# A change to a kernel

A Trainium2 kernel in raw Bass. Each change is traced through the code before it is run; then its result is given, and at the end why.

## The inputs

From the reference program:

~~~python
D_MODEL = 1024
BATCH = 1
SEQ = 2048
DEPTH = 1
N_META = 16
MLA_HEADS = 4
QK_NOPE_DIM = 128
QK_ROPE_DIM = 64
QK_HEAD_DIM = QK_NOPE_DIM + QK_ROPE_DIM
V_HEAD_DIM = 128
Q_LORA_RANK = 256
KV_LORA_RANK = 256
ROPE_THETA = 10000.0
Q_BLOCK = 128
DN_HEADS = 4
DN_HEAD_DIM = 128
DN_WIDTH = DN_HEADS * DN_HEAD_DIM
DN_CONV_WIDTH = 4
DN_CHUNK = 64
MIX_WIDTH = MLA_HEADS * V_HEAD_DIM + DN_WIDTH
IN_COLS = Q_LORA_RANK + KV_LORA_RANK + QK_ROPE_DIM + 3 * DN_WIDTH + DN_WIDTH + 2 * DN_HEADS
D_FF = 2816
FFN_CONV_WIDTH = 3
NORM_EPS = 1e-6
kernel_name = "hymba_mla_gdn_convglu_layer"
_drawn_inputs = setup_inputs
def setup_inputs(seed: int = 0) -> dict:
    key = jax.random.key(seed)
    ks = jax.random.split(key, 26)
    f32 = jnp.float32
    nrm = lambda k, shape, scale: jax.random.normal(k, shape, f32) * scale
    gain = lambda k, shape: 1.0 + 0.02 * jax.random.normal(k, shape, f32)
    Ld = DEPTH
    dt = jnp.exp(jax.random.uniform(ks[14], (Ld, DN_HEADS), f32, math.log(1e-3), math.log(1e-1)))
    return {
        "x": nrm(ks[0], (BATCH, SEQ, D_MODEL), 1.0),
        "meta_tokens": nrm(ks[1], (N_META, D_MODEL), 1.0),
        "attn_norm_w": gain(ks[2], (Ld, D_MODEL)),
        "w_in": nrm(ks[3], (Ld, D_MODEL, IN_COLS), D_MODEL ** -0.5),
        "q_a_norm_w": gain(ks[4], (Ld, Q_LORA_RANK)),
        "w_q_b": nrm(ks[5], (Ld, Q_LORA_RANK, MLA_HEADS * QK_HEAD_DIM), Q_LORA_RANK ** -0.5),
        "kv_a_norm_w": gain(ks[6], (Ld, KV_LORA_RANK)),
        "w_kv_b": nrm(ks[7], (Ld, KV_LORA_RANK, MLA_HEADS * (QK_NOPE_DIM + V_HEAD_DIM)), KV_LORA_RANK ** -0.5),
        "q_norm_w": gain(ks[8], (Ld, QK_HEAD_DIM)),
        "k_norm_w": gain(ks[9], (Ld, QK_HEAD_DIM)),
        "mla_out_norm_w": gain(ks[10], (Ld, V_HEAD_DIM)),
        "dn_conv_w": nrm(ks[11], (Ld, DN_CONV_WIDTH, 3 * DN_WIDTH), DN_CONV_WIDTH ** -0.5),
        "dn_A_log": jnp.log(jax.random.uniform(ks[12], (Ld, DN_HEADS), f32, 1.0, 16.0)),
        "dn_dt_bias": dt + jnp.log(-jnp.expm1(-dt)),
        "dn_out_norm_w": gain(ks[13], (Ld, DN_HEAD_DIM)),
        "w_out": nrm(ks[15], (Ld, MIX_WIDTH, D_MODEL), MIX_WIDTH ** -0.5),
        "ffn_norm_w": gain(ks[16], (Ld, D_MODEL)),
        "w_gate": nrm(ks[17], (Ld, D_MODEL, D_FF), D_MODEL ** -0.5),
        "w_up": nrm(ks[18], (Ld, D_MODEL, D_FF), D_MODEL ** -0.5),
        "ffn_conv_w": nrm(ks[19], (Ld, FFN_CONV_WIDTH, D_FF), FFN_CONV_WIDTH ** -0.5),
        "ffn_conv_b": nrm(ks[20], (Ld, D_FF), 0.01),
        "w_down": nrm(ks[21], (Ld, D_FF, D_MODEL), D_FF ** -0.5),
    }
def setup_inputs(seed=0):
    import zlib
    import numpy as np
    out = dict(_drawn_inputs(seed))
    spreads = {}
    factors = {'q_a_norm_w': 4.972,
     'kv_a_norm_w': 2.909,
     'q_norm_w': 4.541,
     'k_norm_w': 4.69,
     'mla_out_norm_w': 11.256,
     'dn_out_norm_w': 21.721,
     'ffn_norm_w': 4.694,
     'ffn_conv_b': 27.318}
    for name, (base, spread) in spreads.items():
        noise = np.random.default_rng([zlib.crc32(name.encode()), seed]).standard_normal(out[name].shape)
        drawn = base * np.exp(spread * noise) if base else spread * noise
        out[name] = __import__('jax').numpy.asarray(drawn.astype(out[name].dtype))
    for name, factor in factors.items():
        out[name] = (out[name] * factor).astype(out[name].dtype)
    return out
~~~

## The kernel

This version passes the check below. Parts that the changes do not touch are left out, as marked.

~~~python
import collections
from contextlib import ExitStack
import numpy as np
import concourse.bass as bass
from concourse import mybir
F32 = mybir.dt.float32
F32R = mybir.dt.float32r
ALU = mybir.AluOpType
ACT = mybir.ActivationFunctionType
AX = mybir.AxisListType
P = 128
SEQ = 2048
# ... lines 13 to 18 left out
HEADS = 4
NOPE, ROPE, VD = 128, 64, 128
# ... lines 21 to 23 left out
DNW = 512
CHUNK = 64
DN_PAD = (-N_META) % CHUNK
CHUNKS = (DN_PAD + L) // CHUNK
# ... lines 28 to 42 left out
    def step(t, nxt, prev):
        if nxt is not None and front:
            front(*nxt)
        if mid:
            mid(*t)
        if prev is not None and back:
            back(*prev)
# ... lines 50 to 61 left out
def steps(eng, n, *parts):
    first, last = min(o for o, _ in parts), max(o for o, _ in parts)
# ... lines 64 to 81 left out
    def sb(self, name, shape, dt=F32):
        return self.ctx.enter_context(self.nc.sbuf_tensor(f"{self.stage}_{name}", shape, dt, side=self.side))
    def ps(self, name, shape, dt=F32):
        return self.ctx.enter_context(self.nc.psum_tensor(f"{self.stage}_{name}", shape, dt))
    def sem(self, name):
        self.made.append(self.nc.alloc_semaphore(f"{self.stage}_{name}"))
        return self.made[-1]
    def sems(self, name, n=2):
        return [self.sem(f"{name}{i}") for i in range(n)]
# ... lines 91 to 100 left out
def stage_project(nc, A, S):
    with ExitStack() as ctx:
# ... lines 103 to 131 left out
        def _(sp):
# ... lines 133 to 143 left out
            sp.dma_start(gain[:, :], A["attn_norm_w"][0:1, :].to_broadcast([P, D])).then_inc(consts, 16)
# ... lines 145 to 163 left out
        def _(pool):
# ... lines 165 to 191 left out
            for n, name in enumerate(("q_a_norm_w", "kv_a_norm_w")):
                pool.dma_start(S["q_lat_gain"][:, n * LORA:(n + 1) * LORA],
                               A[name][0:1, :].to_broadcast([P, LORA])).then_inc(S["q_consts"], 16)
            for n, name in enumerate(("q_norm_w", "k_norm_w")):
                pool.dma_start(S["q_nope_gain"][:, n:n + 1], A[name][0, 0:NOPE].unsqueeze(1)).then_inc(S["q_consts"], 16)
                pool.dma_start(S["q_rope_gain"][:, n, :], A[name][0:1, NOPE:QK].to_broadcast([P, ROPE])).then_inc(S["q_consts"], 16)
# ... lines 198 to 325 left out
def stage_qkv(nc, A, S):
    with ExitStack() as ctx:
# ... lines 328 to 344 left out
        kv = [r.sb(f"kv{i}", [P, HEADS, NOPE + VD]) for i in range(2)]
# ... lines 346 to 369 left out
        squares_made, sums, sums_all, roots_made, inverses = (
            r.sems(x) for x in ("squares_made", "sums", "sums_all", "roots_made", "inverses"))
# ... lines 372 to 374 left out
        turned, qx_ready, kx_ready, stored, v_stored = r.sems("turned"), r.sems("qx_ready"), r.sems("kx_ready"), r.sems("stored"), r.sems("v_stored")
# ... lines 376 to 378 left out
        def _(sp):
# ... lines 380 to 387 left out
            def store_values(t, s, u):
                sp.wait_ge(kv_out[s], u + 1)
                sp.dma_start(S["v"][:, t * P:t * P + P, :].rearrange("h p d -> p h d"), kv[s][:, :, NOPE:]).then_inc(v_stored[s], 16)
            def store(t, s, u):
# ... lines 392 to 394 left out
                for x, to in ((qx, S["qT"]), (kx, S["kT"])):
                    sp.dma_start(to[:, 0:NOPE, cols].rearrange("h d t -> d h t"), x[s][:, 0:4, :]).then_inc(stored[s], 16)
                    for odd in range(2):
                        rows = slice(odd * ROPE, odd * ROPE + ROPE)
                        heads = to.rearrange("(g o) d t -> o g d t", o=2)[odd]
                        sp.dma_start(heads[:, NOPE:QK, cols].rearrange("g d t -> d g t"),
                                     x[s][rows, 4:6, :]).then_inc(stored[s], 16)
# ... lines 402 to 411 left out
            for s in range(2):
                sp.wait_ge(stored[s], 96 * ((TILES + 1 - s) // 2))
# ... lines 414 to 448 left out
        def _(act):
# ... lines 450 to 473 left out
            def heads(t, s, u):
# ... lines 475 to 482 left out
                act.activation(kv[s][:, :, :].rearrange("p h d -> p (h d)"), pKV[:, :], ACT.Copy).then_inc(kv_out[s], 1)
            def squares(t, s, u):
                act.wait_ge(q_out[s], u + 1)
                if t:
                    act.wait_ge(sums[1 - s], u + s)
                act.activation(junk[:, :], q[s][:, :, :].rearrange("p h d -> p (h d)"), ACT.Square)
                act.wait_ge(kv_out[s], u + 1)
                act.activation(junk_k[:, :, :], kv[s][:, :, 0:NOPE], ACT.Square).then_inc(squares_made[s], 1)
# ... lines 491 to 494 left out
            def out(t, s, u):
                act.wait_ge(turned[s], u + 1)
                if u:
                    act.wait_ge(stored[s], 96 * u)
# ... lines 499 to 506 left out
        def _(dve):
# ... lines 508 to 533 left out
            def heads(t, s, u):
# ... lines 535 to 538 left out
                dve.tensor_reduce(hs[s][:, 0, 4:8], junk_k[:, :, :], AX.X, ALU.add).then_inc(sums[s], 1)
                dve.wait_ge(sums[s], u + 1)
                dve.wait_ge(lat_sum[s], u + 1)
                dve.tensor_scalar(hs[s][:, 0, 4:8], hs[s][:, 0, 4:8], kss[t % KPE_RING][:, :], None, ALU.add).then_inc(sums_all[s], 1)
            def scale(t, s, u):
# ... lines 544 to 551 left out
                dve.tensor_tensor(kn[s][:, :, :], kv[s][:, :, 0:NOPE],
                                  hs[s][:, 2, 4:8].unsqueeze(2).to_broadcast([P, HEADS, NOPE]), ALU.mult).then_inc(k_scaled[s], 1)
            def out_nope(t, s, u):
                dve.wait_ge(turned[s], u + 1)
                if u:
                    dve.wait_ge(stored[s], 96 * u)
# ... lines 558 to 605 left out
def plain(n, *parts):
    first, last = min(o for o, _ in parts), max(o for o, _ in parts)
    for t in range(-last, n - first):
        for o, part in parts:
            if 0 <= t + o < n:
                part(t + o, (t + o) % 2, (t + o) // 2)
# ... lines 612 to 640 stand in the diff
    sums, turned, stored = r.sem("sums"), r.sem("turned"), r.sem("stored")
    def load(pool):
        assert DN_PAD + N_META == CHUNK
        pool.wait_ge(cleared, 1)
        rows = S["tok"][:, TOKW - 2 * HEADS:TOKW]
        for hh in range(2):
            pool.dma_start(ab[hh * C2:hh * C2 + C2, 1:CHUNKS, :],
                          rows[N_META:L, :].rearrange("(c i) e -> i c e", i=CHUNK)).then_inc(loaded, 16)
            pool.dma_start(ab[hh * C2 + DN_PAD:hh * C2 + C2, 0, :], rows[0:N_META, :]).then_inc(loaded, 16)
        pool.dma_start(bias[:, :], A["dn_dt_bias"][0:1, :].to_broadcast([P, HEADS])).then_inc(loaded, 16)
        pool.dma_start(a_log[:, :], A["dn_A_log"][0:1, :].to_broadcast([P, HEADS])).then_inc(loaded, 16)
    def finished(act):
        act.wait_ge(stored, 16)
# ... lines 654 to 657 left out
    def masks_made(pool):
        n = [1]
        def step(ins):
            n[0] += 1
            ins.then_inc(pool_step, 1)
        def keep(ap, pattern, base, mult, fill=0.0, op=ALU.is_ge):
            pool.wait_ge(pool_step, n[0])
# ... lines 665 to 677 stand in the diff
        act.wait_ge(chain_v, 1)
        act.activation(xabs[:, :, :], x[:, :, :], ACT.Abs).then_inc(chain_a, 1)
        act.wait_ge(chain_a, 1)
        act.activation(e1[:, :, :], xabs[:, :, :], ACT.Exp, scale=-1.0).then_inc(chain_a, 1)
        act.wait_ge(chain_a, 2)
        act.wait_ge(cleared, 1)
        act.activation(l1[:, :, :], e1[:, :, :], ACT.Ln, bias=ones[:, :])
        act.activation(eb[:, :, :], ab[:, :, HEADS:], ACT.Exp, scale=-1.0)
        act.activation(a_exp[:, :], a_log[:, :], ACT.Exp).then_inc(chain_a, 1)
    def sums_out(act):
        act.wait_ge(sums, 1)
        act.activation(gc[:, :, :].rearrange("p c g -> p (c g)"), pA[:, 0:W], ACT.Copy).then_inc(chain_a, 1)
        act.activation(gl[:, :, :].rearrange("p c g -> p (c g)"), pA[:, W:2 * W], ACT.Copy)
        for hh in range(2):
            o = act.activation(egl[:, :, :, hh].rearrange("p c g -> p (c g)"), pB[:, hh * W:(hh + 1) * W], ACT.Exp)
        o.then_inc(chain_a, 1)
    def ends(act):
# ... lines 695 to 704 stand in the diff
            n[0] += 1
            ins.then_inc(chain_v, 1)
            if wait:
                dve.wait_ge(chain_v, n[0])
        dve.wait_ge(loaded, 96)
        dve.tensor_scalar(x[:, :, HEADS:], ab[:, :, HEADS:], -1.0, None, ALU.mult)
        step(dve.tensor_tensor(x[:, :, 0:HEADS], ab[:, :, 0:HEADS],
                               bias[:, :].unsqueeze(1).to_broadcast([P, NC, HEADS]), ALU.add))
        dve.wait_ge(chain_a, 3)
        step(dve.scalar_tensor_tensor(out=sp_[:, :, :], in0=x[:, :, :], scalar=0.0, in1=l1[:, :, :],
                                      op0=ALU.max, op1=ALU.add))
        step(dve.tensor_tensor(g4[:, :, :], sp_[:, :, 0:HEADS],
                               a_exp[:, :].unsqueeze(1).to_broadcast([P, NC, HEADS]), ALU.mult))
        step(dve.tensor_scalar(eb1[:, :, :], eb[:, :, :], 1.0, None, ALU.add))
        step(dve.reciprocal(beta4[:, :, :], eb1[:, :, :]))
        dve.wait_ge(masks, 1)
        for hh in range(2):
            rows = HALVES[hh]
            dve.tensor_scalar(g[rows, 0:CHUNKS, :], g4[rows, 0:CHUNKS, hh::2], -1.0, None, ALU.mult)
            o = dve.tensor_copy(sc[rows, BETA, :, :], beta4[rows, :, hh::2])
        step(o)
        for hh in range(2):
            o = dve.memset(g[hh * C2:hh * C2 + 32, 0, :], 0.0)
        step(o)
        for hh in range(2):
            o = dve.memset(g[hh * C2 + 32:hh * C2 + DN_PAD, 0, :], 0.0)
        step(o)
        dve.wait_ge(chain_a, 5)
        step(dve.tensor_tensor(gd[:, :, :], gl[:, :, :], gc[:, :, :], ALU.subtract))
        for hh in range(2):
            rows = HALVES[hh]
            o = dve.tensor_tensor(sc[rows, GLB, :, :], gc[rows, :, :], sp_[rows, :, HEADS + hh::2], ALU.subtract)
        step(o)
        step(dve.tensor_scalar(sc[:, NGC, :, :], gc[:, :, :], -1.0, Q_LOG, ALU.mult, ALU.add))
        dve.wait_ge(chain_a, 6)
        step(dve.tensor_copy(g4[:, 0, 0:1], sc[:, ED, 0, 0:1]))
    def products(pe):
# ... lines 742 to 751 stand in the diff
    def bank_free(pe):
        pe.wait_ge(chain_a, 7)
    return load, cleared_made, masks_made, decays, sums_out, ends, vectors, products, turn, finished, bank_free
def delta_masks(r, pool, S):
# ... lines 756 to 758 left out
    def step(ins):
        n[0] += 1
        ins.then_inc(pool_step, 1)
    def settle():
        pool.wait_ge(pool_step, n[0])
    def keep(ap, pattern, base, mult, op, fill):
        settle()
        step(pool.affine_select(out=ap, in_=ap, compare_op=op, fill=fill, base=base, pattern=pattern,
                                channel_multiplier=mult))
    def halves(to, of):
        settle()
        for hh in range(2):
# ... lines 771 to 794 left out
def stage_conv(nc, A, S):
    with ExitStack() as ctx:
        r = Room(nc, ctx, "cv")
        MT, TAPS = CV_MT, CV_TAPS
        NG, CG = 2, 3
        N = L // (NG * CG)
        YW = DT * P
        TURNED = 2 * DNW // P
        u_hi, w_raw, taps_in = S["cv_u_hi"], S["cv_w_raw"], S["cv_taps_in"]
        u_lo = r.sb("u_lo", [P, KD, L], F32R)
        w_hi = [r.sb(f"w_hi{i}", [P, KD, P], F32R) for i in range(2)]
        w_lo = [r.sb(f"w_lo{i}", [P, KD, P], F32R) for i in range(2)]
# ... lines 807 to 813 stand in the diff
        consts, id_made, taps_turned, zeroed = S["cv_consts"], S["id_made"], r.sem("taps_turned"), r.sem("zeroed")
        taps_ready, hi_loaded, lo_loaded = r.sem("taps_ready"), S["cv_hi_loaded"], r.sems("lo_loaded", NG)
        w_loaded, w_half, w_ready = S["cv_w_loaded"], r.sems("w_half"), r.sems("w_ready")
# ... lines 817 to 823 stand in the diff
        NQ = len(QUADS)
        ACT_QUADS, DVE_QUADS = (NQ + 1) // 2, NQ // 2
# ... lines 826 to 831 stand in the diff
        @block.sync
        def _(sp):
            for g in range(NG):
# ... lines 835 to 837 left out
            def load(t, s, u):
                if t < 2:
                    return
                sp.wait_ge(w_ready[s], u)
# ... lines 842 to 848 stand in the diff
            def store_turned(t, s, u):
                if t < TURNED:
# ... lines 851 to 859 stand in the diff
            gates_load(pool)
            gates_masks(pool)
            pool.memset(raw[:, 0:TAPS - 1], 0.0).then_inc(zeroed, 1)
            for s in range(2):
                pool.memset(y[s][:, 0:DN_PAD], 0.0).then_inc(zeroed, 1)
                pool.memset(y[s][:, DN_PAD + L:YW], 0.0).then_inc(zeroed, 1)
# ... lines 866 to 868 left out
        def _(act):
# ... lines 870 to 882 left out
            def silu(t, s, u):
                if t == MT - 1:
                    for g in range(NG):
# ... lines 886 to 891 stand in the diff
            def copy(q):
                blocks = QUADS[q][1]
                def run(t, s, u):
                    if t >= TURNED:
                        return
                    if t and q == 0:
                        act.wait_ge(stored, 16 * t)
                    act.wait_ge(turned[s], turns_of(t) + q + 1)
                    if q == NQ - 1:
                        act.wait_ge(out_dve, DVE_QUADS * (t + 1))
                    act.activation(ob[:, int(blocks[0]):int(blocks[-1]) + 1, :], pT[q % 2][:, 0:len(blocks), :],
                                   ACT.Copy).then_inc(out_act, 1)
# ... lines 904 to 909 left out
            plain(MT, (-2, copy(4)), (1, split), (-1, silu), (0, gates_part(gates_decays)), (0, out(0)),
# ... lines 911 to 913 left out
        def _(dve):
            dve.wait_ge(taps_turned, 1)
            dve.tensor_copy(taps[:, :], pT[0][:, 0, 0:TAPS * MT]).then_inc(taps_ready, 1)
# ... lines 917 to 920 left out
            def convolve(t, s, u):
# ... lines 922 to 928 left out
                if y_stores_of(t):
                    dve.wait_ge(y_stored[s], y_stores_of(t))
# ... lines 931 to 955 left out
            def out(q):
                blocks = QUADS[q][1]
                def run(t, s, u):
                    if t >= TURNED:
                        return
                    if t and q == 1:
                        dve.wait_ge(stored, 16 * t)
                    dve.wait_ge(turned[s], turns_of(t) + q + 1)
                    dve.tensor_copy(ob[:, int(blocks[0]):int(blocks[-1]) + 1, :], pT[q % 2][:, 0:len(blocks), :]).then_inc(out_dve, 1)
# ... lines 965 to 970 left out
        def _(pe):
            pe.wait_ge(id_made, 2)
            pe.wait_ge(consts, 16)
            pe.transpose(pT[0][:, 0, 0:TAPS * MT], taps_in[:, :], ident[0:TAPS * MT, 0:TAPS * MT]).then_inc(taps_turned, 1)
# ... lines 975 to 994 left out
            def turn(q):
                blocks = QUADS[q][1]
                def run(t, s, u):
                    if t >= TURNED:
                        return
                    if q == 0:
                        pe.wait_ge(active[s], u + 1)
# ... lines 1002 to 1005 left out
                    if q % 2 == 0:
                        if ACT_QUADS * t + q // 2:
                            pe.wait_ge(out_act, ACT_QUADS * t + q // 2)
                    elif DVE_QUADS * t + q // 2:
                        pe.wait_ge(out_dve, DVE_QUADS * t + q // 2)
# ... lines 1011 to 1029 left out
CV_MT, CV_TAPS = 3 * DNW // P, 4
# ... lines 1031 to 1034 left out
DT = -(-CHUNKS // 2)
UNITS = 4
NC = 2 * DT
GLB, NGC, ED, BETA = range(4)
KINDS = 4
C2 = P // 2
HALVES = (slice(0, C2), slice(C2, P))
Q_LOG = -0.5 * float(np.log(P))
def stage_delta(nc, A, S):
    with ExitStack() as ctx:
        r = Room(nc, ctx, "dn")
        UH = UNITS * C2
        STEPS = LEVELS - 1
# ... lines 1048 to 1057 stand in the diff
        lg = [r.sb(f"lg{i}", [P, 2 * UNITS]) for i in range(2)]
        rr = [r.sb(f"rr{i}", [P, 2 * UNITS]) for i in range(2)]
        scs = [r.sb(f"scs{i}", [P, 3, UNITS]) for i in range(2)]
        kscale = [r.sb(f"kscale{i}", [P, UNITS]) for i in range(2)]
        qscale = [r.sb(f"qscale{i}", [P, UNITS]) for i in range(2)]
        offs = [r.sb(f"offs{i}", [P, 2, UNITS, C2]) for i in range(2)]
        dec = r.sb("dec", [P, 2, UNITS, C2])
# ... lines 1065 to 1067 left out
        nn = r.sb("nn", [P, 2, UNITS, C2])
        xx = [r.sb(f"xx{i}", [P, UNITS, 2, C2]) for i in range(2)]
        nt = [r.sb(f"nt{i}", [P, STEPS, UNITS, C2]) for i in range(2)]
        pr = r.sb("pr", [P, UNITS, C2])
        qt = [r.sb(f"qt{i}", [P, UNITS, 2, C2]) for i in range(2)]
        qk = [r.sb(f"qk{i}", [P, UNITS, C2]) for i in range(2)]
        kd = [r.sb(f"kd{i}", [P, UNITS, P]) for i in range(2)]
        wt = [r.sb(f"wt{i}", [P, 2, UNITS, C2]) for i in range(2)]
# ... lines 1076 to 1079 left out
        pK = r.ps("pK", [P, UNITS, 2, C2])
        pB = r.ps("pB", [P, 512])
        pX = [r.ps(f"pX{i}", [P, 512]) for i in range(2)]
        pS = [r.ps(f"pS{i}", [P, 4, P]) for i in range(2)]
        pU = r.ps("pU", [P, UNITS, P])
        pW = r.ps("pW", [P, 512])
# ... lines 1086 to 1092 stand in the diff
        late_ready, scaled, kk, n_ready, qk_ready = (r.sems(x) for x in ("late_ready", "scaled", "kk", "n_ready", "qk_ready"))
        bt_done, bt_out, x_part, x0_ready, x1_ready, nt_ready = (
            r.sems(x) for x in ("bt_done", "bt_out", "x_part", "x0_ready", "x1_ready", "nt_ready"))
        p_done, p_out, q_done, x_step = (r.sems(x) for x in ("p_done", "p_out", "q_done", "x_step"))
        u_done, w_done, u_out, w_out = (r.sems(x) for x in ("u_done", "w_done", "u_out", "w_out"))
        ws, v_ready, ks, s_ready, o_done, o_out, stored = (
            r.sems(x) for x in ("ws", "v_ready", "ks", "s_ready", "o_done", "o_out", "stored"))
        block = ctx.enter_context(nc.Block())
        def load_rows(queue, t):
            rows = S["dtok"][t * P:t * P + P, :].rearrange("(c t) (e h d) -> h t c e d", c=2, h=2, d=P)
            for hh in range(2):
                for c in range(2):
                    queue.dma_start(kv[t % LOADS][HALVES[hh], c, :, :], rows[hh, :, c]).then_inc(loaded[t % LOADS], 16)
# ... lines 1106 to 1118 stand in the diff
                                 g_rows[:, HALVES[hh]].unsqueeze(0).to_broadcast([C2, UNITS, C2])).then_inc(loaded[t % LOADS], 16)
                sp.dma_start(gall[t % LOADS][:, :, :].rearrange("p u n -> p (u n)"),
                             g_rows.rearrange("u n -> (u n)").unsqueeze(0).to_broadcast([P, UNITS * P])).then_inc(loaded[t % LOADS], 16)
            def load_attention(t, s, u):
                if t in (4, 5):
# ... lines 1124 to 1127 left out
                    for half in HALVES:
                        sp.dma_start(f(S["at_qr_lo"][n][half, :]), S["qT"][h, NOPE:QK, cols]).then_inc(S["at_q_loaded"][n], 16)
                if 6 <= t < 6 + AT_GROUPS:
# ... lines 1131 to 1133 left out
                    for half in HALVES:
# ... lines 1135 to 1145 left out
            def store(c):
                def run(t, s, u):
                    sp.wait_ge(o_out[c], t + 1)
                    rows = S["o_dn"][bass.ds(t * P + c * CHUNK, CHUNK), :].rearrange("t (g h d) -> h t g d", h=2, d=P)
                    for hh in range(2):
                        sp.dma_start(rows[hh], osb[c][HALVES[hh], :, :]).then_inc(stored[c], 16)
                return run
            plain(DT, (LOADS, load), (-1, store(0)), (-1, store(1)), (0, load_attention))
            for c in range(2):
                sp.wait_ge(stored[c], 32 * DT)
        @block.gpsimd
        def _(pool):
            pool.memset(st[0][:, :, :], 0.0).then_inc(state_clear, 1)
# ... lines 1159 to 1161 left out
            def offsets(t, s, u):
                pool.wait_ge(loaded[t % LOADS], 128 * (t // LOADS + 1))
# ... lines 1164 to 1185 left out
            def scale(t, s, u):
# ... lines 1187 to 1193 left out
                pool.tensor_tensor(kbg[s][:, :, :].rearrange("p (c g) d -> p c g d", c=2), kv[t % LOADS][:, :, 0:2, :],
                                   kscale[s][:, :].rearrange("p (c g) -> p c g", c=2).unsqueeze(3).to_broadcast([P, 2, 2, P]),
                                   ALU.mult).then_inc(scaled[s], 1)
            def start(half, t, s, u, ready):
                pool.tensor_tensor(xx[s][:, :, half, :], nn[:, half, :, :],
                                   level_of[0][:, :].unsqueeze(1).to_broadcast([P, UNITS, C2]), ALU.mult).then_inc(x_part[half], 1)
                pool.wait_ge(x_part[half], t + 1)
                pool.tensor_tensor(xx[s][:, :, half, :], xx[s][:, :, half, :],
                                   ident[:, :].unsqueeze(1).to_broadcast([P, UNITS, C2]), ALU.add).then_inc(ready[s], 1)
# ... lines 1203 to 1205 left out
            def levels(t, s, u):
                pool.wait_ge(bt_out[s], u + 1)
                for lv in range(1, LEVELS):
                    pool.tensor_tensor(nt[s][:, lv - 1, :, :], nn[:, 1, :, :],
                                       level_of[lv][:, :].unsqueeze(1).to_broadcast([P, UNITS, C2]),
                                       ALU.mult).then_inc(nt_ready[s], 1)
                    if lv == 1:
                        start(1, t, s, u, x1_ready)
# ... lines 1214 to 1220 stand in the diff
                act.wait_ge(sums[1 - s], u + s)
                act.activation(sqk[:, :, :].rearrange("p (c g) d -> p c g d", c=2), kv[t % LOADS][:, :, 0:2, :], ACT.Square)
                act.activation(sqq[:, :, :, :], kqT[t % LOADS][:, HEADS:, :].rearrange("p m (c i) -> p c m i", c=2),
                               ACT.Square).then_inc(squared[s], 1)
            def inverse(t, s, u):
                act.wait_ge(sums[s], u + 1)
# ... lines 1227 to 1244 left out
            def row_decay(t, s, u):
                act.wait_ge(loaded[t % LOADS], 128 * (t // LOADS + 1))
                act.wait_ge(late_ready[1 - s], u + s)
                act.activation(egr[:, :, :], gall[t % LOADS][:, :, :], ACT.Exp, bias=q_log[:, :]).then_inc(egr_ready[s], 1)
            def turned(t, s, u):
# ... lines 1250 to 1252 left out
                act.activation(nn[:, 1, :, :], pB[:, 0:UH].rearrange("p (u n) -> p u n", n=C2), ACT.Copy).then_inc(bt_out[s], 1)
# ... lines 1254 to 1259 left out
            def out(c):
                def run(t, s, u):
                    act.wait_ge(o_done[c], t + 1)
                    act.wait_ge(stored[c], 32 * t)
# ... lines 1264 to 1278 left out
        def _(dve):
            dve.wait_ge(state_clear, 1)
            def square_sums(t, s, u):
# ... lines 1282 to 1285 left out
                dve.tensor_copy(ss[s][:, UNITS:], pB[:, UH:UH + UNITS]).then_inc(sums[s], 1)
# ... lines 1287 to 1337 left out
        def _(pe):
            pe.wait_ge(state_clear, 1)
            def q_norm(t, s, u):
                pe.wait_ge(squared[s], u + 1)
                pe.wait_ge(sums[1 - s], u + s)
# ... lines 1343 to 1349 left out
            def products(t, s, u):
                pe.wait_ge(loaded[t % LOADS], 128 * (t // LOADS + 1))
# ... lines 1352 to 1359 left out
            def turn(t, s, u):
                pe.wait_ge(n_ready[s], u + 1)
                pe.wait_ge(bt_out[1 - s], u + s)
                pe.wait_ge(sums[s], u + 1)
# ... lines 1364 to 1367 left out
            def first(lv):
# ... lines 1369 to 1457 left out
def stage_attention(nc, A, S):
    with ExitStack() as ctx:
# ... lines 1460 to 1527 left out
        rows = [[r.sb(f"row{i}_{j}", [P, WIDEST[i] - P * (QB - 1 - j)]) for j in range(QB)] for i in range(2)]
# ... lines 1529 to 1541 left out
        step = S["wo_step"]
# ... lines 1543 to 1549 left out
        loaded = S["at_loaded"]
# ... lines 1551 to 1555 left out
        stored = [r.sem("stored0"), S["wo_stored"]]
        block = ctx.enter_context(nc.Block())
        @block.sync
        def _(sp):
# ... lines 1560 to 1568 left out
            def load_part(h, what, g):
# ... lines 1570 to 1572 left out
                if what == "v":
# ... lines 1574 to 1576 left out
                    sp.dma_start(f(v[s][:, QB * g:QB * g + QB, 1, :]),
                                 S["v"][h, at:at + GW, :].rearrange("(j p) d -> p j d", p=P)).then_inc(loaded[what][g], 16)
                elif what == "k":
                    if h >= 2:
                        sp.wait_ge(qk_done, PB[GROUPS * (h - 1)])
                    sp.dma_start(f(k_lo[s][:, cols]), S["kT"][h, 0:NOPE, cols]).then_inc(loaded[what][g], 16)
                else:
                    for half in HALVES:
                        sp.dma_start(kr_raw[half, cols], S["kT"][h, NOPE:QK, cols]).then_inc(loaded[what][g], 16)
# ... lines 1586 to 1598 left out
            sp.wait_ge(stored[0], 16 * (LAST_HEAD // 2 + 1))
# ... lines 1600 to 1604 left out
        def _(pool):
# ... lines 1606 to 1610 left out
            def first_gate():
# ... lines 1612 to 1614 left out
                for half, gain in ((1, 1), (0, 0)):
                    part = slice(half * DNW, (half + 1) * DNW)
                    pool.tensor_tensor(yg[:, part].rearrange("p (h d) -> p h d", d=P),
                                       first_y[:, part].rearrange("p (h d) -> p h d", d=P),
                                       S["wo_gain"][:, gain:gain + 1, :].to_broadcast([P, HEADS, P]), ALU.mult).then_inc(step["gated"], 1)
# ... lines 1620 to 1631 left out
            for n, (h, g) in enumerate(ORDER):
                at = N_META + GW * g
                pool.wait_ge(o_done, n + 1)
                pool.dma_start(S["o_mla"][at:at + GW, h * VD:h * VD + VD].rearrange("(i p) d -> p i d", p=P),
                               o_sb[n % 2][:, :, :]).then_inc(stored[n % 2], 16)
                if n == 4:
                    for k in range(OUT_EARLY):
                        pool.dma_start(S["wo_raw"][:, k, :], A["w_out"][0, k * P:k * P + P, :]).then_inc(S["wo_loaded"][k], 16)
                    for i, name in enumerate(("mla_out_norm_w", "dn_out_norm_w")):
                        pool.dma_start(S["wo_gain"][:, i, :], A[name][0:1, :].to_broadcast([P, VD])).then_inc(S["wo_gains"], 16)
# ... lines 1642 to 1645 left out
            pool.wait_ge(stored[0], 16 * NG // 2)
            pool.wait_ge(m_stored, 16)
        @block.scalar
        def _(act):
# ... lines 1650 to 1658 left out
            def split(h, x):
                (what, g), s = SPLITS[x], h % 2
                cols, js = key_part(g), slice(QB * g, QB * g + QB)
                act.wait_ge(loaded[what][g], (32 if what == "kr" else 16) * (h + 1))
# ... lines 1663 to 1760 left out
        def _(dve):
# ... lines 1762 to 1814 left out
            def norm(n):
                dve.wait_ge(t_done, TURN[n, None] + 1)
                dve.wait_ge(inverted, n + 1)
                if n >= 2:
                    dve.wait_ge(stored[n % 2], 16 * (n // 2))
                dve.tensor_tensor(o_sb[n % 2][:, :, :], pT[TURN[n, None] % NPT][:, :, :],
                                  stat[n % 2][:, 2, :].unsqueeze(2).to_broadcast([P, QB, VD]), ALU.mult).then_inc(o_done, 1)
# ... lines 1822 to 1832 left out
            def first_scale():
                dve.wait_ge(step["yg_ready"], 1)
                dve.wait_ge(step["rooted"], 1)
                dve.tensor_tensor(mix.rearrange("p (h d) -> p h d", d=P), yg.rearrange("p (h d) -> p h d", d=P),
                                  out_st[:, 2, :].unsqueeze(2).to_broadcast([P, 2 * HEADS, P]), ALU.mult).then_inc(step["mixed"], 1)
# ... lines 1838 to 1985 left out
    rows = [k_lo[:, i * D:(i + 1) * D] for i in range(2)] + [
        v[:, 4 * i:4 * i + 4, :, :].rearrange("p j x d -> p (j x d)") for i in range(4)]
# ... lines 1988 to 1995 left out
def stage_out(nc, A, S):
    with ExitStack() as ctx:
# ... lines 1998 to 2011 left out
        y = [r.sb("y0", [P, NH, P]), S["wo_y1"]]
# ... lines 2013 to 2181 left out
        def _(dve):
# ... lines 2183 to 2192 left out
            def sums(t, s, u):
# ... lines 2194 to 2294 left out
def down_parts(nc, ctx, A, S, pM, mem, after, U, bank_out):
# ... lines 2296 to 2299 left out
    A_RING, RAW_RING, Y_RING = 3, 8, 5
# ... lines 2301 to 2308 left out
    y_loaded, y_step, y_ready, y_stored = r.sems("y_loaded", Y_RING), r.sem("y_step"), r.sem("y_ready"), r.sems("y_stored", Y_RING)
# ... lines 2310 to 2326 left out
    def out_place(n):
        _, i, p = outs[n]
        row, col = OUT_CORNER[i]
        first = p // 4 * 1024 + row * 512 + p % 4 * P
# ... lines 2331 to 2361 left out
    def scalar(act):
        def load_y(n):
            first, cols = out_place(n)
# ... lines 2365 to 2367 left out
        def store_y(n):
            first, cols = out_place(n)
# ... lines 2370 to 2416 left out
        for s in range(Y_RING):
            act.wait_ge(y_stored[s], 16 * len(range(s, len(outs), Y_RING)))
# ... lines 2419 to 2496 left out
def stage_gate_up(nc, A, S):
    with ExitStack() as ctx:
# ... lines 2499 to 2501 left out
        TAPS = 3
        HALO = TAPS - 1
# ... lines 2504 to 2542 left out
        conv_begun, conv_step, convolved, active = (r.sems(x) for x in ("conv_begun", "conv_step", "convolved", "active"))
# ... lines 2544 to 2569 left out
        ring = w_ring[:, :, :, :, :].rearrange("p r x k n -> p (r x k n)")
# ... lines 2571 to 2711 left out
        def _(act):
# ... lines 2713 to 2735 left out
            def before(n):
# ... lines 2737 to 2739 left out
                if halo_set(n):
                    act.wait_ge(halo_done, n + 1)
                    first = bank(2 * n + 1, 0)[:, 2 * P:2 * P + 2 * HALO].rearrange("p (r t) -> p r t", t=HALO)
                else:
                    j = n % PAIRS
                    act.wait_ge(halo_kept, j + 1)
                    first = halo[:, 2 * j:2 * j + 2, :]
                act.activation(gb[:, :, 0:HALO], first, ACT.Copy).then_inc(halo_out, 1)
# ... lines 2748 to 2764 left out
            def keep(n):
                if halo_set(n):
                    act.wait_ge(c12_gate, n + 1)
                    act.wait_ge(c22_gate, n + 1)
                    act.activation(halo[:, 2 * n:2 * n + 2, :], gb[:, :, 2 * B:2 * B + HALO], ACT.Copy).then_inc(halo_kept, 1)
            def silu(n, row):
                act.wait_ge(convolved[row], n + 1)
                act.activation(acc[:, row, :, :], acc[:, row, :, :], ACT.Silu).then_inc(active[row], 1)
# ... lines 2773 to 2805 left out
        def _(dve):
# ... lines 2807 to 2868 left out
            def up_product(n, row, col, t, made):
                dve.wait_ge(active[row], n + 1)
# ... lines 2871 to 2991 left out
def build(nc, A, S):
# ... lines 2993 to 3001 left out
    with (nc.cleanup_on_exit(), ExitStack() as whole, ExitStack() as project_to_qkv, ExitStack() as qkv_to_conv, ExitStack() as conv_to_delta,
# ... lines 3003 to 3009 left out
        S["qw_loaded"], S["q_consts"] = r.sem("loaded"), r.sem("consts")
# ... lines 3011 to 3017 left out
        r = Room(nc, conv_to_delta, "cd")
        S["sc"], S["egl"] = r.sb("sc", [P, KINDS, NC, 2]), r.sb("egl", [P, NC, 2, 2])
# ... lines 3020 to 3025 stand in the diff
        S["at_k_lo"], S["at_v"] = r.sb("k_lo", [P, L], F32R), r.sb("v", [P, SEQ // P, 2, VD], F32R)
        r = of_delta = Room(nc, delta_to_attention, "da", "right")
# ... lines 3028 to 3036 left out
        S["wo_loaded"], S["wo_gains"] = r.sems("loaded", KD), r.sem("gains")
        S["wo_m"] = [r.sb(f"m{i}", [P, L], F32R) for i in range(2)]
        S["wo_y1"], S["wo_o_sb"], S["wo_stored"] = r.sb("y1", [P, 2 * HEADS, P]), r.sb("o_sb", [P, AT_QB, VD]), r.sem("stored")
# ... lines 3040 to 3067 left out
    S = {name: nc.dram_tensor(f"scr_{name}", shape, F32, kind="Internal").ap() for name, shape in SCRATCH.items()}
# ... lines 3069 to 3078 left out
~~~

## The check

Each version is built for the chip and then run in the instruction-level simulator with its race detector on. The run must end, and the outputs must be finite and agree with the reference within bounds. A version can fail by a data race, a semaphore race, a deadlock, NaN or inf, wrong values, a read of memory that it has not written, or a refusal by the build. The simulator fills memory that was never written with NaN and refuses most reads of bytes that still belong to an earlier tile.

## Change 1, to the kernel above

~~~diff
--- before.py
+++ after.py
@@ -612,29 +612,27 @@
 def gates(nc, ctx, A, S, bank, ident, id_made):
     r = Room(nc, ctx, "gt")
     W = NC * 2
-    tri = r.sb("tri", [P, P])
-    same = r.sb("same", [P, P])
-    only = [r.sb(f"only{i}", [P, P]) for i in range(2)]
+    kqT, kv, grow, gall = (S[f"dn_{x}0"] for x in ("kqT", "kv", "grow", "gall"))
+    kv_flat, grow_flat, gall_flat = (kv[:, :, :, :].rearrange("p c e d -> p (c e d)"), grow[:, :, :].rearrange("p u n -> p (u n)"),
+                                     gall[:, :, :].rearrange("p u n -> p (u n)"))
+    def within(flat, first, width):
+        return flat[:, first:first + NC * width].rearrange("p (c e) -> p c e", e=width)
+    tri, same, only = kqT[:, 0, :], kqT[:, 1, :], [kqT[:, 2 + i, :] for i in range(2)]
     ones = r.sb("ones", [P, 1])
     ab = r.sb("ab", [P, NC, 2 * HEADS])
     bias = r.sb("bias", [P, HEADS])
     a_log = r.sb("a_log", [P, HEADS])
     a_exp = r.sb("a_exp", [P, HEADS])
-    x = r.sb("x", [P, NC, 2 * HEADS])
-    xabs = r.sb("xabs", [P, NC, 2 * HEADS])
-    e1 = r.sb("e1", [P, NC, 2 * HEADS])
-    l1 = r.sb("l1", [P, NC, 2 * HEADS])
+    x, xabs, e1 = (within(kv_flat, i * NC * 2 * HEADS, 2 * HEADS) for i in range(3))
+    g, gc, gl = (within(kv_flat, 3 * NC * 2 * HEADS + i * NC * 2, 2) for i in range(3))
+    l1, eb = within(gall_flat, 0, 2 * HEADS), within(gall_flat, NC * 2 * HEADS, HEADS)
+    g4 = within(grow_flat, 0, HEADS)
     sp_ = r.sb("softplus", [P, NC, 2 * HEADS])
-    g4 = r.sb("g4", [P, NC, HEADS])
-    eb = r.sb("eb", [P, NC, HEADS])
     eb1 = r.sb("eb1", [P, NC, HEADS])
     beta4 = r.sb("beta4", [P, NC, HEADS])
-    g = r.sb("g", [P, NC, 2])
-    gc = r.sb("gc", [P, NC, 2])
-    gl = r.sb("gl", [P, NC, 2])
     gd = r.sb("gd", [P, NC, 2])
     egl, sc = S["egl"], S["sc"]
-    gct = r.sb("gct", [W, P])
+    gct = kqT[0:W, 4, :]
     pA, pB, pC = bank[:, 0:2 * W], bank[:, 2 * W:4 * W], bank[:, 4 * W:4 * W + P]
     pool_step, cleared, masks, loaded = r.sem("pool_step"), r.sem("cleared"), r.sem("masks"), r.sem("loaded")
     chain_v, chain_a = r.sem("chain_v"), r.sem("chain_a")
@@ -665,13 +663,13 @@
             step(pool.affine_select(out=ap, in_=ap, compare_op=op, fill=fill, base=base, pattern=pattern,
                                     channel_multiplier=mult))
         for m in (tri, same, *only):
-            step(pool.memset(m[:, :], 1.0))
-        keep(only[0][:, :], [[0, P]], C2 - 1, -1)
-        keep(only[1][:, :], [[0, P]], -C2, 1)
-        keep(tri[:, :], [[1, P]], 0, -1)
+            step(pool.memset(m, 1.0))
+        keep(only[0], [[0, P]], C2 - 1, -1)
+        keep(only[1], [[0, P]], -C2, 1)
+        keep(tri, [[1, P]], 0, -1)
         for m in (tri, same):
-            keep(m[:, :], [[-C2, 2], [0, C2]], 0, 1)
-        keep(same[:, :], [[C2, 2], [0, C2]], C2 - 1, -1)
+            keep(m, [[-C2, 2], [0, C2]], 0, 1)
+        keep(same, [[C2, 2], [0, C2]], C2 - 1, -1)
         pool.wait_ge(pool_step, n[0])
         pool.memset(g[:, :, :], 0.0).then_inc(masks, 1)
     def decays(act):
@@ -695,10 +693,10 @@
         act.wait_ge(chain_v, 9)
         act.activation(sc[:, ED, :, :], gd[:, :, :], ACT.Exp).then_inc(chain_a, 1)
         act.wait_ge(turned, 1)
-        act.activation(gct[:, :], pC[0:W, :], ACT.Copy).then_inc(chain_a, 1)
+        act.activation(gct, pC[0:W, :], ACT.Copy).then_inc(chain_a, 1)
         act.wait_ge(chain_a, 7)
         act.wait_ge(chain_v, 12)
-        act.dma_start(S["gcr"], gct[:, :]).then_inc(stored, 16)
+        act.dma_start(S["gcr"], gct).then_inc(stored, 16)
     def vectors(dve):
         n = [0]
         def step(ins, wait=True):
@@ -742,10 +740,10 @@
         pe.wait_ge(chain_v, 8)
         pe.wait_ge(id_made, 2)
         gf = g[:, :, :].rearrange("p c g -> p (c g)")
-        pe.matmul(pA[:, 0:W], tri[:, :], gf, start=True, stop=True)
-        pe.matmul(pA[:, W:2 * W], same[:, :], gf, start=True, stop=True)
-        pe.matmul(pB[:, 0:W], only[0][:, :], gf, start=True, stop=True)
-        pe.matmul(pB[:, W:2 * W], only[1][:, :], gf, start=True, stop=True).then_inc(sums, 1)
+        pe.matmul(pA[:, 0:W], tri, gf, start=True, stop=True)
+        pe.matmul(pA[:, W:2 * W], same, gf, start=True, stop=True)
+        pe.matmul(pB[:, 0:W], only[0], gf, start=True, stop=True)
+        pe.matmul(pB[:, W:2 * W], only[1], gf, start=True, stop=True).then_inc(sums, 1)
     def turn(pe):
         pe.wait_ge(chain_a, 5)
         pe.transpose(pC[0:W, :], gc[:, :, :].rearrange("p c g -> p (c g)"), ident[:, :]).then_inc(turned, 1)
@@ -807,7 +805,7 @@
         ident = S["ident"]
         taps = r.sb("taps", [P, TAPS * MT])
         raw = r.sb("raw", [P, TAPS - 1 + L])
-        y = [r.sb(f"y{i}", [P, YW]) for i in range(2)]
+        y = [r.sb("y0", [P, YW]), S["cv_y1"]]
         ob = r.sb("ob", [P, DT, P])
         pG = [r.ps(f"pG{i}", [P, CG, 512]) for i in range(NG)]
         pT = [r.ps(f"pT{i}", [P, 4, P]) for i in range(2)]
@@ -817,7 +815,7 @@
         product, raw_out, conv_step = r.sems("product"), r.sems("raw_out", NG), r.sem("conv_step")
         convolved, active, turned = r.sems("convolved"), r.sems("active"), r.sems("turned")
         last_part = r.sems("last_part", NG)
-        out_act, out_dve, stored, y_stored = r.sem("out_act"), r.sem("out_dve"), r.sem("stored"), r.sems("y_stored")
+        out_act, out_dve, stored, y_stored = r.sem("out_act"), r.sem("out_dve"), r.sem("stored"), [r.sem("y_stored0"), S["cv_y_stored1"]]
         (gates_load, gates_cleared, gates_masks, gates_decays, gates_sums, gates_ends, gates_vectors, gates_products, gates_turn,
          gates_finished, gates_bank_free) = gates(nc, ctx, A, S, pT[1][:, :, :].rearrange("p q n -> p (q n)"), ident, id_made)
         QUADS = [(q, list(b)) for q, b in enumerate(np.array_split(np.arange(DT), -(-DT // 4)))]
@@ -826,6 +824,8 @@
         column = cv_column
         def turns_of(t):
             return NQ * len([i for i in range(t % 2, t, 2) if i < TURNED])
+        LAST_PLACE = 2 * HEADS - 1
+        assert (column(MT - 1) + HEADS) % (2 * HEADS) == LAST_PLACE and (MT - 1) % 2 == 1
         def y_stores_of(t):
             return 16 * len([i for i in range(t % 2, t, 2) if column(i) < TURNED])
         block = ctx.enter_context(nc.Block())
@@ -842,7 +842,26 @@
                 at = C_QKV + column(t) * P
                 sp.dma_start(w_raw[s][:, :, :], A["w_in"][0].rearrange("(k p) n -> p k n", p=P)[
                     :, :, at:at + P]).then_inc(w_loaded[s], 16)
+            def load_delta():
+                loaded = S["dn_loaded0"]
+                gates_finished(sp)
+                sp.wait_ge(stored, 16 * TURNED)
+                for s in range(2):
+                    sp.wait_ge(y_stored[s], y_stores_of(MT - 2 + s))
+                sp.dma_start(S["dn_kqT0"][:, 0:LAST_PLACE, :], S["yT"][0:LAST_PLACE, :, 0:P].rearrange("m p n -> p m n")).then_inc(loaded, 16)
+                rows = S["dtok"][0:P, :].rearrange("(c t) (e h d) -> h t c e d", c=2, h=2, d=P)
+                for hh in range(2):
+                    for c in range(2):
+                        sp.dma_start(S["dn_kv0"][HALVES[hh], c, :, :], rows[hh, :, c]).then_inc(loaded, 16)
+                g_rows = S["gcr"][0:UNITS, :]
+                for hh in range(2):
+                    sp.dma_start(S["dn_grow0"][HALVES[hh], :, :],
+                                 g_rows[:, HALVES[hh]].unsqueeze(0).to_broadcast([C2, UNITS, C2])).then_inc(loaded, 16)
+                sp.dma_start(S["dn_gall0"][:, :, :].rearrange("p u n -> p (u n)"),
+                             g_rows.rearrange("u n -> (u n)").unsqueeze(0).to_broadcast([P, UNITS * P])).then_inc(loaded, 16)
             def store(t, s, u):
+                if t == MT - 1:
+                    load_delta()
                 if column(t) < TURNED:
                     sp.wait_ge(active[s], u + (NG if t == MT - 1 else 1))
                     sp.dma_start(S["yT"][(column(t) + HEADS) % (2 * HEADS)], y[s][:, :]).then_inc(y_stored[s], 16)
@@ -851,9 +870,7 @@
                     sp.wait_ge(out_act, ACT_QUADS * (t + 1))
                     sp.dma_start(S["dtok"][:, t * P:t * P + P].rearrange("(j p) d -> p j d", p=P), ob[:, :, :]).then_inc(stored, 16)
             plain(MT, (1, load), (-1, store), (-2, store_turned))
-            sp.wait_ge(stored, 16 * TURNED)
-            for s in range(2):
-                sp.wait_ge(y_stored[s], y_stores_of(MT + s))
+            sp.wait_ge(y_stored[0], y_stores_of(MT))
         @block.gpsimd
         def _(pool):
             gates_cleared(pool)
@@ -886,6 +903,9 @@
                         act.wait_ge(last_part[g], 1)
                         part = y[s][:, DN_PAD + g * CG * N:DN_PAD + (g + 1) * CG * N]
                         act.activation(part, part, ACT.Silu).then_inc(active[s], 1)
+                        if g == 0:
+                            act.wait_ge(active[s], u + 1)
+                            act.activation(S["dn_kqT0"][:, LAST_PLACE, :], y[s][:, 0:P], ACT.Copy)
                     return
                 act.wait_ge(convolved[s], u + 1)
                 act.activation(y[s][:, DN_PAD:DN_PAD + L], y[s][:, DN_PAD:DN_PAD + L], ACT.Silu).then_inc(active[s], 1)
@@ -1048,10 +1068,10 @@
         LOADS = 3
         level_of, ident, off, eps, q_log, ones = (S[f"dn_{x}"] for x in ("level", "ident", "off", "eps", "q_log", "ones"))
         sc, egl = S["sc"], S["egl"]
-        kqT = [r.sb(f"kqT{i}", [P, 2 * HEADS, P]) for i in range(LOADS)]
-        kv = [r.sb(f"kv{i}", [P, 2, 4, P]) for i in range(LOADS)]
-        grow = [r.sb(f"grow{i}", [P, UNITS, C2]) for i in range(LOADS)]
-        gall = [r.sb(f"gall{i}", [P, UNITS, P]) for i in range(LOADS)]
+        kqT = [S["dn_kqT0"]] + [r.sb(f"kqT{i}", [P, 2 * HEADS, P]) for i in range(1, LOADS)]
+        kv = [S["dn_kv0"]] + [r.sb(f"kv{i}", [P, 2, 4, P]) for i in range(1, LOADS)]
+        grow = [S["dn_grow0"]] + [r.sb(f"grow{i}", [P, UNITS, C2]) for i in range(1, LOADS)]
+        gall = [S["dn_gall0"]] + [r.sb(f"gall{i}", [P, UNITS, P]) for i in range(1, LOADS)]
         sqk = r.sb("sqk", [P, UNITS, P])
         sqq = r.sb("sqq", [P, 2, HEADS, C2])
         ss = [r.sb(f"ss{i}", [P, 2 * UNITS]) for i in range(2)]
@@ -1086,7 +1106,7 @@
         pP = [p[:, 0:P].rearrange("p (u n) -> p u n", n=C2) for p in pX]
         pQ = [p[:, P:3 * P].rearrange("p (u x n) -> p u x n", u=2, x=2) for p in pX]
         pO, pV = pU[:, 0:2, :], pW[:, 0:2 * P].rearrange("p (g n) -> p g n", g=2)
-        state_clear, loaded = r.sem("state_clear"), r.sems("loaded", LOADS)
+        state_clear, loaded = r.sem("state_clear"), [S["dn_loaded0"]] + r.sems("loaded", LOADS - 1)
         squared, qn_done, sums, logs, roots = (r.sems(x) for x in ("squared", "qn_done", "sums", "logs", "roots"))
         small_ready, kscale_ready, offs_ready, dec_strict, dec_causal, egr_ready = (
             r.sems(x) for x in ("small_ready", "kscale_ready", "offs_ready", "dec_strict", "dec_causal", "egr_ready"))
@@ -1106,13 +1126,16 @@
         @block.sync
         def _(sp):
             def load(t, s, u):
+                if t == 0:
+                    return
+                if t == 1:
+                    sp.wait_ge(S["cv_y_stored1"], 16 * HEADS)
                 if t >= LOADS:
                     sp.wait_ge(late_ready[(t - LOADS) % 2], (t - LOADS) // 2 + 1)
                     sp.wait_ge(kk[(t - LOADS) % 2], (t - LOADS) // 2 + 1)
                 cols = slice(t * P, t * P + P)
                 sp.dma_start(kqT[t % LOADS][:, :, :], S["yT"][:, :, cols].rearrange("m p n -> p m n")).then_inc(loaded[t % LOADS], 16)
-                if t:
-                    load_rows(sp, t)
+                load_rows(sp, t)
                 g_rows = S["gcr"][t * UNITS:t * UNITS + UNITS, :]
                 for hh in range(2):
                     sp.dma_start(grow[t % LOADS][HALVES[hh], :, :],
@@ -1214,7 +1237,6 @@
             plain(DT, (1, small), (0, late), (1, scale), (2, offsets), (1, start_x), (1, levels))
         @block.scalar
         def _(act):
-            load_rows(act, 0)
             act.preload_act_table_set("natural_log_exp_and_others")
             def square(t, s, u):
                 act.wait_ge(loaded[t % LOADS], 128 * (t // LOADS + 1))
@@ -3020,6 +3042,9 @@
         S["dn_level"], S["dn_off"] = ([r.sb(f"{x}{i}", [P, C2]) for i in range(n)] for x, n in (("level", LEVELS), ("off", 2)))
         S["dn_ident"] = r.sb("ident", [P, C2])
         S["dn_eps"], S["dn_q_log"], S["dn_ones"] = (r.sb(x, [P, 1]) for x in ("eps", "q_log", "ones"))
+        S["dn_kqT0"], S["dn_kv0"] = r.sb("kqT0", [P, 2 * HEADS, P]), r.sb("kv0", [P, 2, 4, P])
+        S["dn_grow0"], S["dn_gall0"] = r.sb("grow0", [P, UNITS, C2]), r.sb("gall0", [P, UNITS, P])
+        S["cv_y1"], S["cv_y_stored1"], S["dn_loaded0"] = r.sb("y1", [P, DT * P]), r.sem("y_stored1"), r.sem("loaded0")
         run(stage_conv)
         done_with(of_qkv, qkv_to_conv)
         r = Room(nc, delta_to_out, "do", "right")
~~~

### Trace

1. The hunks in order.
 - `gates` buffers: `tri`, `same`, `only`, `gct` become slots 0 to 4 of `S["dn_kqT0"]`; `x`, `xabs`, `e1`, `g`, `gc`, `gl` go to `dn_kv0`; `l1`, `eb` to `dn_gall0`; `g4` to `dn_grow0`.
 - `masks_made`, `ends`, `products`: the same operands, now as APs.
 - `stage_conv`: `y[1]` becomes `S["cv_y1"]`, `y_stored[1]` becomes `S["cv_y_stored1"]`; `LAST_PLACE` and its assert are added.
 - `load_delta` on SP: reads DRAM `yT`, `dtok`, `gcr`; writes the four `dn_*0` tiles; adds to `dn_loaded0`. It runs before the store of t = 11.
 - Stage tail: only `y_stored[0]` is awaited.
 - `silu`: ScalarE copies `y[1][:, 0:P]` into slot 7 of `dn_kqT0`.
 - `stage_delta`: slot 0 of each load ring and `loaded[0]` come from `S`; load 0 is skipped; t = 1 waits on `cv_y_stored1`; `load_rows(act, 0)` goes.
 - `build`: allocates these tiles and semaphores.

2. Sizes. L = 2064, DN_PAD = 48, CHUNKS = 33, DT = 17, NC = 34, W = 68, YW = 2176. In `kv` (1024 floats), three views of 272 end at 816, and three of 68 end at 1020. `gall` has 512 floats: `l1` takes 0 to 271 and `eb` 272 to 407. `grow` has 256 and `g4` takes 136. `gct` is slot 4 on 68 partitions, and slot 7 is apart from slots 0 to 4. No views overlap. All are F32 SBUF operands in contiguous runs, and the matmuls still take fp32 operands from SBUF into the same PSUM ranges.

3. Are the gate temporaries dead when `load_delta` overwrites them? It calls `gates_finished(sp)`, which is `act.wait_ge(stored, 16)` on the gates' semaphore. That DMA is issued after `act.wait_ge(chain_a, 7)` and `act.wait_ge(chain_v, 12)`. Counting VectorE's steps: x 1, softplus 2, g4 3, eb1 4, beta4 5, g and BETA 6, two memset steps 7 and 8, gd 9, GLB 10, NGC 11, the last `g4` copy 12. So the last VectorE write to `g4` is done. PE's reads of the masks and `g` precede `sums`, its read of `gc` precedes `turned`, and ScalarE waits for both. The DMA's own read of `gct` is over at 16. This closes.

4. Load 0 count: one `kqT`, four `kv`, two `grow`, one `gall` give 8 DMAs, hence 128. The waits in delta are `128 * (t // LOADS + 1)`, which is 128 for t = 0. Slot 7 is written by ScalarE without an increment, inside the conv block; its readers belong to the next block. The count agrees with the constant.

5. The ScalarE copy. After the g = 0 part (columns 48 to 1079) it waits `active[s] >= u + 1`, u = 5, so 6. Five earlier odd tiles gave 5, and the g = 0 part gives 6. For g = 1 the part adds after the wait, so it cannot satisfy it. Columns 0 to 47 come from Pool's memset; the direct ScalarE wait on `zeroed`, if any, is in left-out lines. The copy reads `y[1]` while nothing else writes columns 0 to 127. Place 7 is pinned by the assert on `column(MT - 1)`.

6. `dtok` inside `load_delta`. `plain(MT, (1, load), (-1, store), (-2, store_turned))` runs `store(11)` at loop t = 12. `store_turned(7)` was issued at loop t = 9. `sp.wait_ge(stored, 16 * TURNED)` asks for 128, all eight stores. `dtok` is complete before it is read.

7. `yT` inside `load_delta`. The read is `S["yT"][0:LAST_PLACE, :, 0:P]`, places 0 to 6. Which t writes which place? `dtok` is filled by t = 0 to 7 and is read as `e` = 4 groups of two-head blocks, of which `kv[..., 0:2, :]` are the keys; these eight t values are therefore keys and values. The four q columns are left for t = 8 to 11. `cv_column` is left out, but the assert puts t = 11 at place 7, the last q place, and the new `S["cv_y_stored1"], 16 * HEADS` counts four odd stores. t = 10 is then a q column, below TURNED, and its store goes to one of places 4 to 6.

8. Does SP wait for that store? The lines are `for s in range(2): sp.wait_ge(y_stored[s], y_stores_of(MT - 2 + s))`.
 - s = 1: `y_stores_of(11)` runs over i = 1, 3, 5, 7, 9. Qualifying are 1, 3, 9 if keys are t = 0 to 3, giving 48: every odd store before t = 11.
 - s = 0: `y_stores_of(10)` runs over i = 0, 2, 4, 6, 8. Qualifying are 0, 2, 8, giving 48. i = 10 is not in the range.
 The removed tail used `y_stores_of(MT + s)`, which for s = 0 is `range(0, 12, 2)`, includes 10 and gives 64. The new tail still waits for that 64, but after `load_delta` has issued its DMAs.

9. Can anything else order store 10 before the read? Store 10 is issued on SP at loop t = 11 after `active[0]`. At loop t = 12 `store(11)` begins with `load_delta()`. The waits between are the gates' `stored`, the dtok `stored` (128) and the two above; none depends on store 10. VectorE's `dve.wait_ge(y_stored[s], y_stores_of(t))` in `convolve` reaches at most t = 11, with no even tile after 10. Both DMAs leave from SP, but the Trainium skill (DMA: Bandwidth & Descriptors) says that one queue, even one engine, does not order a read after an earlier write; only the full completion semaphore does. So the load of place 6 at columns 0 to 127 is unordered with the write of those DRAM bytes.

10. Could the 48 be a semaphore race instead? `convolve(10)` waits `y_stored[0] >= 48` before it writes `y[0]`, and store 10 follows `active[0]`. Store 8 has landed before store 10 can increment, so the 48 is met only by earlier stores. The semaphore use is ordered; the fault is the DRAM bytes.

11. The rest. Delta's t = 1 load waits `cv_y_stored1 >= 64`, the fourth odd store, t = 11; the even stores are covered by the conv tail. `cv_y1` is allocated in `conv_to_delta`, beside the slot-0 tiles, so the store of t = 11 may overrun into delta. With `y1` now live during delta, about 8.5 KiB per partition is added there; the total cannot be formed from the printed lines. Nothing here comes before step 9.

12. Weighing: the missing wait for tile 10 is present on every schedule, since no chain of semaphores connects store 10 to the first DMA of `load_delta`. A race detector should report it on DRAM `yT` before any value is compared. The remaining doubts are the unseen `cv_column` and the delta space total. The forecast is a data race between the store of t = 10 and the early read of `yT`.

Verdict before the run: it fails with a data race (chance of passing: 6 in 100).

### Result

The version failed with a data race.

~~~text
RaceCondition: Single-core race (core 0)
READ(scr_yT) without proper synchronization with prior op WRITE(scr_yT) that updates cv_y_stored0 to 64, but this READ only waited on cv_y_stored0 >= 48. Both are SDMA packets (numbered per (queue, engine) ring, over the whole run, in the order their producers registered them): prior is packets on HWDGE queue of SP (qSPDynamicHW) engines 0,1,2,3,4,5,6,7,8,9,10,11,12,13,14,15 (#306 on engine 0); current is packets on HWDGE queue of SP (qSPDynamicHW) engines 0,1,2,3,4,5,6,7,8,9,10,11,12,13,14,15 (#307 on engine 0): same ring (engine 0), but no packet from #306 up to (not including) #307 carries  [cut]
Prior Instruction I-4691 :  SP DMACopy wait:S[cv_active0]>=6 out=[dt.float32@scr_yT_set+1671168:[[2176, 128], [1, 2176]]] in=[dt.float32@cv_y0_set:[[2176, 128], [1, 2176]]] queue=qSPDynamicHW mode=Copy oob_is_err=True cce_op=AluOpType.bypass single_packet=False ant_dge_precooked=True  update:S[cv_y_stored0]+=16
Current Instruction I-4696 :  SP DMACopy wait:S[cd_y_stored1]>=48 out=[dt.float32@cd_kqT0_set:[[1024, 128], [128, 7], [1, 128]]] in=[dt.float32@scr_yT_set:[[2176, 128], [278528, 7], [1, 128]]] queue=qSPDynamicHW mode=Copy oob_is_err=True cce_op=AluOpType.bypass single_packet=False ant_dge_precooked=True  update:S[cd_loaded0]+=16
~~~

## Trying a fix

Steps 7 to 9 found this. The prior write starts at 1671168 = 6 * 278528, place 6, and brings `cv_y_stored0` to 64; the read waited for 48. The repair must count t = 10 before `load_delta` reads; the odd count of 48 stays.

~~~diff
--- before.py
+++ after.py
@@ -848,5 +848,5 @@
                 sp.wait_ge(stored, 16 * TURNED)
                 for s in range(2):
-                    sp.wait_ge(y_stored[s], y_stores_of(MT - 2 + s))
+                    sp.wait_ge(y_stored[s], y_stores_of(MT - s))
                 sp.dma_start(S["dn_kqT0"][:, 0:LAST_PLACE, :], S["yT"][0:LAST_PLACE, :, 0:P].rearrange("m p n -> p m n")).then_inc(loaded, 16)
                 rows = S["dtok"][0:P, :].rearrange("(c t) (e h d) -> h t c e d", c=2, h=2, d=P)
~~~

With MT = 12 the bounds become 64 for the even stores and 48 for the odd ones, so all seven places read have landed. SP issues the store of t = 10 one loop turn earlier, so the larger wait can be met and adds no deadlock. The closing wait for 64 is now redundant but harmless. What remains is a fault that the race hid: an ordering in left-out lines. None shows in the printed code. Chance of passing: 87 in 100.

The patched version passed the check.

The run confirms the cause and shows neither a space overrun nor a second ordering fault; the patched version was not run on a chip. The patch cures the race: the even wait now includes the store of t = 10, the odd wait keeps its 48, and no unneeded store is awaited. It gives up the overlap of the early load with that store. The closing wait on `y_stored[0]` stays, met already.

## Why change 1 failed

The rule that decides the case is the one in the Trainium skill (DMA: Bandwidth & Descriptors): a DMA that reads what an earlier DMA wrote must wait for the earlier one's full completion semaphore, and a shared queue is no substitute. Before the change the stage tail gave that protection, waiting for `y_stores_of(MT + s)` on both semaphores before the next stage read `yT`. A chip could be harmed too: the load could take stale bytes of place 6 (not run).

The trace in hindsight. The forecast was right, and by the real cause: steps 8 and 9 hold and decide the case.

Step 7 left tile 10 at "one of places 4 to 6"; the message's offset makes it 6. The split of keys in step 8 was conditional on the unseen `cv_column`, yet its 48 and 64 match the message. The space total left open in step 11 did not stop the build. Step 5's direct wait on `zeroed` rested on left-out lines; the failure does not settle it, but the patched version keeps the copy and passed. Step 10's dismissal of a semaphore race fits both runs.

To carry over. When a load from DRAM is moved ahead of a wait that covered it, recount for each semaphore which stores the remaining waits include, against every place the load reads; sharing the issuing queue does not order the load's read after the store's write.
